# A change to a kernel

A Trainium2 kernel in raw Bass. Each change is traced through the code before it is run; then its result is given, and at the end why.

## The inputs

From the reference program:

~~~python
D_MODEL = 1024
BATCH = 1
SEQ = 512
DEPTH = 2
DEC_BATCH = 8
DEC_SEQ = 16
PAST_LEN = 512
CHUNK = 64
D_FF = 2816
N_HEADS = 8
N_KV_HEADS = 2
HEAD_DIM = 64
GROUP = N_HEADS // N_KV_HEADS
WINDOW = 128
WIN_CHUNKS = WINDOW // CHUNK
ATT_SCALE = HEAD_DIM ** -0.5
ATT_WIDTH = N_HEADS * HEAD_DIM
KV_WIDTH = N_KV_HEADS * HEAD_DIM
POOL_WIDTH = 256
POOL_WINDOWS = (2, 4, 8, 16)
N_POOL_GROUPS = 4
POOL_GROUP = POOL_WIDTH // N_POOL_GROUPS
POOL_HIST = 15
CONV_WIDTH = 256
CONV_K = 3
CONV_HIST = CONV_K - 1
N_BRANCH = 3
MIX_WIDTH = POOL_WIDTH + ATT_WIDTH + CONV_WIDTH
IN_WIDTH = POOL_WIDTH + ATT_WIDTH + 2 * KV_WIDTH + 3 * CONV_WIDTH + N_BRANCH * D_MODEL
N_NORMS = 6
RMS_EPS = 1e-6
kernel_name = "hybrid_streaming_pool_swa_conv_step"
_drawn_inputs = setup_inputs
def setup_inputs(seed: int = 0) -> dict:
    key = jax.random.key(seed)
    ks = jax.random.split(key, 24)
    f32 = jnp.float32
    def nrm(k, shape, scale):
        return jax.random.normal(k, shape, f32) * scale
    kv_rows = min(WINDOW, PAST_LEN)
    return {
        "x_prompt": nrm(ks[0], (BATCH, SEQ, D_MODEL), 1.0),
        "x_sample": nrm(ks[1], (DEC_BATCH, DEC_SEQ, D_MODEL), 1.0),
        "state_pool": nrm(ks[2], (DEPTH, DEC_BATCH, POOL_HIST, POOL_WIDTH), 1.0),
        "state_conv": nrm(ks[3], (DEPTH, DEC_BATCH, CONV_HIST, CONV_WIDTH), 1.0),
        "cache_k": nrm(ks[4], (DEPTH, DEC_BATCH, kv_rows, N_KV_HEADS, HEAD_DIM), 1.0),
        "cache_v": nrm(ks[5], (DEPTH, DEC_BATCH, kv_rows, N_KV_HEADS, HEAD_DIM), 1.0),
        "norm_g": 1.0 + nrm(ks[6], (DEPTH, N_NORMS, D_MODEL), 0.02),
        "ffn1_w_gate": nrm(ks[7], (DEPTH, D_MODEL, D_FF), D_MODEL ** -0.5),
        "ffn1_w_up": nrm(ks[8], (DEPTH, D_MODEL, D_FF), D_MODEL ** -0.5),
        "ffn1_w_down": nrm(ks[9], (DEPTH, D_FF, D_MODEL), D_FF ** -0.5),
        "w_in": nrm(ks[10], (DEPTH, D_MODEL, IN_WIDTH), D_MODEL ** -0.5),
        "b_gate": nrm(ks[11], (DEPTH, N_BRANCH * D_MODEL), 0.02),
        "w_pool": nrm(ks[12], (DEPTH, N_POOL_GROUPS, POOL_GROUP, POOL_GROUP), POOL_GROUP ** -0.5),
        "pool_scale": 1.0 + nrm(ks[13], (DEPTH, POOL_WIDTH), 0.02),
        "sinks": nrm(ks[14], (DEPTH, N_HEADS), 0.5),
        "w_conv": nrm(ks[15], (DEPTH, CONV_K, CONV_WIDTH), CONV_K ** -0.5),
        "w_branch": nrm(ks[16], (DEPTH, MIX_WIDTH, D_MODEL), POOL_WIDTH ** -0.5),
        "w_out": nrm(ks[17], (DEPTH, D_MODEL, D_MODEL), D_MODEL ** -0.5),
        "ffn2_w_gate": nrm(ks[18], (DEPTH, D_MODEL, D_FF), D_MODEL ** -0.5),
        "ffn2_w_up": nrm(ks[19], (DEPTH, D_MODEL, D_FF), D_MODEL ** -0.5),
        "ffn2_w_down": nrm(ks[20], (DEPTH, D_FF, D_MODEL), D_FF ** -0.5),
    }
def setup_inputs(seed=0):
    import zlib
    import numpy as np
    out = dict(_drawn_inputs(seed))
    spreads = {}
    factors = {'b_gate': 6.921, 'pool_scale': 4.25, 'sinks': 8.0}
    for name, (base, spread) in spreads.items():
        noise = np.random.default_rng([zlib.crc32(name.encode()), seed]).standard_normal(out[name].shape)
        drawn = base * np.exp(spread * noise) if base else spread * noise
        out[name] = __import__('jax').numpy.asarray(drawn.astype(out[name].dtype))
    for name, factor in factors.items():
        out[name] = (out[name] * factor).astype(out[name].dtype)
    return out
~~~

## The kernel

This version passes the check below. Parts that the changes do not touch are left out, as marked.

~~~python
from contextlib import ExitStack
import numpy as np
import concourse.bass as bass
import concourse.mybir as mybir
F32 = mybir.dt.float32
F32R = mybir.dt.float32r
ALU = mybir.AluOpType
ACT = mybir.ActivationFunctionType
AX = mybir.AxisListType.X
ds = bass.ds
P = 128
D = 1024
SEQ, DEC_B, DEC_T = 512, 8, 16
DEPTH = 2
NT = SEQ + DEC_B * DEC_T
HT = NT // 2
HP = SEQ - HT
KD = D // P
FF = 2816
NF = FF // P
FG = NF // 2
CHUNK, HD, NH, NKV = 64, 64, 8, 2
NG = NH // NKV
WIN = 128
# ... lines 25 to 31 left out
FFN_PAIRS = 2 * (FG + KD // 2)
# ... lines 33 to 35 left out
MIX_GROUPS = 4 * MIX_PROJ + 12 * KD + 2 * KD
GROUPS = 8 * FFN_PAIRS + MIX_GROUPS
FFN_PAIR0 = (0, FFN_PAIRS + MIX_PAIRS)
FFN_GROUP0 = (0, 4 * FFN_PAIRS + MIX_GROUPS)
MIX_PAIR0, MIX_GROUP0 = FFN_PAIRS, 4 * FFN_PAIRS
LOADS = 4
PC_G, PC_BG, PC_PS, PC_WC = 0, 48, 72, 74
# ... lines 43 to 53 stand in the diff
def trunk_kernel(nc, x_prompt, x_sample, state_pool, state_conv, cache_k, cache_v, norm_g, ffn1_w_gate,
                 ffn1_w_up, ffn1_w_down, w_in, b_gate, w_pool, pool_scale, sinks, w_conv, w_branch, w_out,
                 ffn2_w_gate, ffn2_w_up, ffn2_w_down, c_ident, c_ones, c_count,
# ... lines 57 to 59 left out
    with ctx:
# ... lines 61 to 68 left out
        def own(name, cols, dt=F32):
            return view(name, cols, take(4 * cols), dt)
        TB = 4 * NT
        at_h, at_x, at_mid, at_y = take(KD * TB), take(2 * KD * TB), take(24 * TB), take(KD * TB)
        h = view("h", KD * NT, at_h)
        x_hi = view("x_hi", KD * NT, at_x, F32R)
        x_lo = view("x_lo", KD * NT, at_x + KD * TB, F32R)
# ... lines 76 to 81 left out
        rows = view("rows", 5 * D, at_mid)
# ... lines 83 to 98 left out
        w_hi = [own(f"w_hi{s}", FG * P, F32R) for s in range(2)]
        w_lo = [own(f"w_lo{s}", FG * P, F32R) for s in range(2)]
# ... lines 101 to 103 left out
        up = [view(f"up{s}", HT, at_tmp + 4 * HT * (4 + s)) for s in range(2)]
        mid = [view(f"mid{s}", HT, at_tmp + 4 * HT * (6 + s)) for s in range(2)]
        sig = [view(f"sig{s}", HT, at_tmp + 4 * HT * (2 + s)) for s in range(6)]
        PB = 4 * (WIN + 1) + 4
        prob = [view(f"prob{s}", PB, at_tmp + 4 * PB * s) for s in range(3)]
# ... lines 109 to 117 stand in the diff
        assert 32 * P + 4 * PE_W <= 6 * 4 * HT
        inv_x = [own(f"inv_x{s}", HT) for s in range(2)]
        xv = [own(f"xv{s}", HT) for s in range(2)]
        k_s = own("k_s", DEC_B * KEYS_S)
        at_vs = take(4 * DEC_B * P)
# ... lines 123 to 126 left out
        prm_rows = view("prm_rows", DEPTH * P, at_kr)
# ... lines 128 to 132 left out
        wp_now = own("wp_now", 2 * P)
        ident, ones = own("ident", P), own("ones", P)
        count = own("count", 2 * 17)
        prm = own("prm", DEPTH * NPC)
        sink_p, sink_s = own("sink_p", DEPTH * 4), own("sink_s", DEPTH)
# ... lines 138 to 143 stand in the diff
        ps = ctx.enter_context(nc.psum_tensor("ps", [P, 8, 512], F32))
        BY, BX = (4, 5), (6, 7)
        def sem(name):
            return ctx.enter_context(nc.semaphore(name))
        raw_loaded = [sem("raw_loaded0"), sem("raw_loaded1")]
        w_hi_made = sem("w_hi_made")
        w_split = sem("w_split")
        group_done = sem("group_done")
        evac = sem("evac")
        silu_done = sem("silu_done")
        mid_made = sem("mid_made")
        mid_hi_made = sem("mid_hi_made")
# ... lines 156 to 164 stand in the diff
        sig_done = sem("sig_done")
        merged = sem("merged")
# ... lines 167 to 176 left out
        new_rows_made = sem("new_rows_made")
        d_made = sem("d_made")
# ... lines 179 to 189 stand in the diff
        class Own:
            def __init__(self, eng, sem_):
                self.eng, self.sem, self.base, self.n, self.outer = eng, sem_, 0, 0, []
            def inc(self, ins):
                ins.then_inc(self.sem, 1)
                self.n += 1
            def wait(self, back=0):
                self.eng.wait_ge(self.sem, self.base + self.n - back)
# ... lines 198 to 200 left out
            def end(self, times):
# ... lines 202 to 204 left out
        def tile(t, k, hf=None):
            return t[:, k * NT:(k + 1) * NT] if hf is None else t[:, k * NT + hf * HT:k * NT + hf * HT + HT]
        def at_tile(t, k, hf):
            return t[:, ds(k * NT + hf * HT, HT)]
        def bank(b, n=HT):
            return ps[:, b, 0:n]
# ... lines 211 to 222 left out
        def q_parts(j, hf):
            pr = q_t[:, 0:NG * SEQ].rearrange("p (c j t) -> p c j t", j=NG, t=CHUNK)[:, :, j]
            if hf == 0:
                return [(pr[:, 0:HT // CHUNK], slice(0, HT), HT // CHUNK)]
            sm = q_t[:, NG * SEQ:].rearrange("p (b j t) -> p b j t", j=NG, t=DEC_T)[:, :, j]
            return [(pr[:, HT // CHUNK:], slice(0, HP), HP // CHUNK), (sm, slice(HP, HT), DEC_B)]
        def cut(ap, sl, b):
            ap = ap[:, sl]
# ... lines 231 to 244 stand in the diff
            for hd in range(NH):
                out.append((sink_s[DEC_T * hd:DEC_T * hd + DEC_T, :],
                            sinks.rearrange("l h -> h l")[hd:hd + 1].to_broadcast([DEC_T, DEPTH])))
            for q in range(2):
                dst = wp[HD * q:HD * q + HD, :].rearrange("p (a q c) -> p a q c", q=2, c=HD)[:, :, q, :]
                out.append((dst, w_pool.rearrange("l (t q) c d -> q c (l t) d", q=2)[q]))
            return out
# ... lines 252 to 260 stand in the diff
                assert len(parts) == LOADS
                for dst, src in parts:
                    sp.dma_start(dst, src).then_inc(raw_loaded[slot], 16)
            def columns(w, l, row0, nk, col, slot):
                src = w[ds(l, 1)].rearrange("a (k p) c -> p (a k) c", p=P)[:, row0 // P:row0 // P + nk, :]
# ... lines 266 to 271 left out
            def q_columns(l, j, slot):
                src = w_in[ds(l, 1)].rearrange("a (k p) c -> p (a k) c", p=P)
# ... lines 274 to 280 left out
            def branch_rows(l, m, slot):
                src = w_branch[ds(l, 1)].rearrange("a r c -> (a r) c")[:, ds(m * P, P)]
# ... lines 283 to 290 left out
            def ffn(n, l, first):
                for g in range(2):
                    pair = l * PAIRS + FFN_PAIR0[n] + (FG + KD // 2) * g
                    with sp.Fori(1 if first and g == 0 else 0, FG) as f:
                        gate_up(pair + f, n, l, f + g * FG)
# ... lines 296 to 302 stand in the diff
                load(pair, 0, columns(w_in, l, 0, KD, COL_K, 0))
                load(pair, 1, columns(w_in, l, 0, KD, COL_V, 1))
# ... lines 305 to 321 left out
            for b in range(5):
                sp.wait_ge(out_act, b + 1)
                sp.wait_ge(out_dve, b + 1)
                dst = o_yp[0, b * P:(b + 1) * P, :] if b < 4 else o_ys.rearrange("b t d -> (b t) d")
                sp.dma_start(dst, rows[:, b * D:(b + 1) * D]).then_inc(y_stored, 16)
            sp.wait_ge(y_stored, 16 * 5)
        @block.tensor
        def _(pe):
            def dots(out, w, s, k0, x, ks, hf, first, last):
                xh, xl = x
                for n, (kw, kx) in enumerate(ks):
                    wh, wl = (t[s][:, kw * P:(kw + 1) * P] for t in (w_hi, w_lo))
                    pe.matmul(out, wh, tile(xh, kx, hf), start=first and n == 0, stop=False)
# ... lines 335 to 374 stand in the diff
                    g = l * GROUPS + FFN_GROUP0[n] + 4 * (FG + KD // 2) * fg
                    if fg == 0:
                        first_pair(pair, g, seam)
# ... lines 378 to 393 left out
            def turn(dst, src, n=P):
                return pe.transpose(dst, src, ident[0:n, 0:n])
            def att_scores(l, i):
                kind, c, w = steps_of(i)
                if i == 0:
                    pe.wait_ge(evac, l * GROUPS + MIX_GROUP0 + 12 + 4)
                    pe.wait_ge(turned_out, 4 * l + 4)
                if i >= 2:
                    pe.wait_ge(exp_in, l * ATT_STEPS + i - 1)
# ... lines 403 to 421 left out
            def att_turn(l, i):
                _, _, w = steps_of(i)
                pe.wait_ge(probs_made, l * ATT_STEPS + i + 1)
                if i >= 1:
                    pe.wait_ge(prob_t_made, l * ATT_STEPS + i)
                alone(pe)
                pr = prob[i % 3][:, 0:4 * (w + 1)].rearrange("p (a k) -> p a k", k=w + 1)
                for a in range(4):
                    mm = turn(ps[0:w, 6, a * P:a * P + P], pr[:, a, 0:w])
                mm.then_inc(probs_turned, 1)
            def att_values(l, i):
                kind, c, w = steps_of(i)
                pe.wait_ge(prob_t_made, l * ATT_STEPS + i + 1)
                if i >= 1:
                    pe.wait_ge(att_ready, l * ATT_STEPS + i)
                alone(pe)
                pt = prob_t[i % 2]
                for g in range(2):
                    hs = slice(HD * g, HD * g + HD)
                    if kind == "p":
                        mm = pe.matmul(ps[hs, 7, 0:2 * P], v_win[0:w, c * P + HD * g:c * P + HD * g + HD],
                                       pt[0:w, 2 * P * g:2 * P * g + 2 * P], start=True, stop=True)
                    else:
                        for j in range(4):
                            o = (c + j) * P + HD * g
                            mm = pe.matmul(ps[hs, 7, j * HD:j * HD + HD], v_s[0:w, o:o + HD],
                                           pt[0:w, j * P + HD * g:j * P + HD * g + HD], start=True, stop=True)
                mm.then_inc(att_done, 1)
            def mixer(l, seam):
                pair, g = l * PAIRS + MIX_PAIR0, l * GROUPS + MIX_GROUP0
                x = (x_hi, x_lo)
# ... lines 453 to 459 stand in the diff
                    turn(ps[:, 4, 240 + 16 * t:256 + 16 * t], sc_raw[0:16, t * P:t * P + P], 16)
                for t in range(4):
                    mm = turn(ps[:, 5, t * P:t * P + P], k_raw[:, t * P:t * P + P])
                mm.then_inc(turned, 1)
                group(pair + 1, g + 5, 1, 1, x, K8, 0)
                pe.wait_ge(evac, g + 8)
                alone(pe)
                for c in range(8):
                    lo, w = max(0, c - 1) * CHUNK, CHUNK if c == 0 else WIN
                    mm = turn(ps[0:w, 6 + c // 4, (c % 4) * P:(c % 4) * P + P], v_t[:, lo:lo + w])
                mm.then_inc(turned, 1)
# ... lines 471 to 475 left out
                turn(ps[:, 4, 2 * P:3 * P], v_t[:, SEQ:NT]).then_inc(turned, 1)
                group(pair + 2, g + 8, 0, 0, x, K8, 0)
                pe.wait_ge(turned_out, 4 * l + 2)
                for b in range(DEC_B):
                    mm = turn(ps[0:DEC_T, 6 + b // 4, (b % 4) * P:(b % 4) * P + P],
                              v_t[:, SEQ + DEC_T * b:SEQ + DEC_T * b + DEC_T])
                mm.then_inc(turned, 1)
# ... lines 483 to 485 left out
                for i in range(16):
# ... lines 487 to 492 left out
                    if i == 14:
                        pe.wait_ge(d_made, l + 1)
                        pe.wait_ge(att_ready, (l + 1) * ATT_STEPS)
                        for t in range(2):
                            for hf in range(2):
                                mm = pe.matmul(bank(4 + 2 * t + hf), wp_of(l, t), tile(d_pool, t, hf), start=True, stop=True)
# ... lines 499 to 506 left out
                for t in range(4):
                    mm = turn(ps[:, 5, t * P:t * P + P], new_rows[:, t * P:t * P + P])
                mm.then_inc(turned, 1)
                pe.wait_ge(att_ready, (l + 1) * ATT_STEPS)
# ... lines 511 to 524 left out
                for q in range(4):
                    if q % 2 == 0:
                        pe.wait_ge(mg_ready, 2 * KD * l + 2 * KD - 1 + q // 2)
                    group(po, go + q, q % 2, q, mg, K8, q // 2)
                with pe.Fori(1, KD // 2 - 1) as i:
                    pair_groups(po + i, go + 4 * i, mg, K8)
# ... lines 531 to 567 stand in the diff
            def stage(pair, s, nk, used):
                act.wait_ge(raw_loaded[s], 16 * LOADS * (pair + 1))
                if used is not None:
                    act.wait_ge(group_done, used)
                act.activation(w_hi[s][:, 0:nk * P], raw[s][:, 0:nk * P], ACT.Copy).then_inc(w_hi_made, 1)
            def square(src, q, waits):
                pos, base_q = q
                for s_, v in waits:
                    act.wait_ge(s_, v)
                act.wait_ge(sq_added, base_q + pos + 1)
                if waits:
                    alone(act)
                act.activation(sq[pos % 2][:, :], src, ACT.Square).then_inc(sq_made, 1)
            def x_tile(j, n, gl, gn, base_q, pos):
                k, hf = j % KD, j // KD
                act.wait_ge(h_ready, 16 * n + j + 1)
# ... lines 584 to 611 stand in the diff
                    g = l * GROUPS + FFN_GROUP0[n] + 4 * (FG + KD // 2) * fg
                    unit = l * 8 * FG + n * 4 * FG + fg * 2 * FG
                    def hidden(f, nk):
                        pf, gf, uf = pair + f, g + 4 * f, unit + 2 * f
                        act.wait_ge(evac, gf + 5)
# ... lines 617 to 619 left out
                        act.activation(at_tile(mid_hi, f, 0), mid[0][:, :], ACT.Copy).then_inc(mid_hi_made, 1)
                        stage(pf + 1, 0, nk, gf + 3)
                        act.wait_ge(evac, gf + 7)
# ... lines 623 to 626 left out
                        act.activation(at_tile(mid_hi, f, 1), mid[1][:, :], ACT.Copy).then_inc(mid_hi_made, 1)
# ... lines 628 to 643 left out
            def copy(dst, src):
                return act.activation(dst, src, ACT.Copy)
# ... lines 646 to 765 left out
                return (d3[:, :, t0:t0 + 4 * DEC_T].rearrange("p j (b t) -> p b j t", b=4),
                        ps[:, 7, 0:2 * P].rearrange("p (b j t) -> p b j t", b=4, j=NG))
# ... lines 768 to 799 stand in the diff
                act.dma_start(sc_raw[0:16, :], state_conv[ds(l, 1)].rearrange("a b t c -> (a b t) c")).then_inc(state_in, 16)
                ck = cache_k[ds(l, 1), :, CHUNK:].rearrange("a (i e) r h d -> (a e) r i (h d)", e=2)
                for e in range(2):
                    act.dma_start(k_raw[CHUNK * e:CHUNK * e + CHUNK, :].rearrange("p (i c) -> p i c", c=P), ck[e]).then_inc(state_in, 16)
                act.dma_start(v_s[DEC_T:KEYS_S, :].rearrange("p (b c) -> p b c", c=P),
                              cache_v[ds(l, 1), :, CHUNK:].rearrange("a b r h d -> r (a b) (h d)")).then_inc(state_in, 16)
# ... lines 806 to 810 left out
                ffn(1, l, 3 * l + 2, (l + 1) % DEPTH, 0)
                act.wait_ge(stored, 16 * STORES * (l + 1))
# ... lines 813 to 819 stand in the diff
            def stage(pair, s, nk):
# ... lines 821 to 848 stand in the diff
                if add:
                    dve.wait_ge(evac, g + q + 4)
                    dve.tensor_tensor(dst, bank(q), dst, ALU.add).then_inc(evac, 1)
# ... lines 852 to 877 stand in the diff
                    g = l * GROUPS + FFN_GROUP0[n] + 4 * (FG + KD // 2) * fg
                    unit = l * 8 * FG + n * 4 * FG + fg * 2 * FG
                    def hidden(f, nk, first=False):
# ... lines 881 to 887 stand in the diff
                                stage(pf + 1, 0, nk)
                            dve.wait_ge(group_done, gf + 2 * hf + 2)
                            dve.tensor_tensor(up[hf][:, :], bank(2 * hf + 1), inv_x[hf][:, :], ALU.mult).then_inc(evac, 1)
                            if hf == 1:
                                stage(pf + 1, 1, nk)
                            dve.wait_ge(evac, gf + 2 * hf + 6)
                            dve.wait_ge(silu_done, uf + hf + 1)
                            dve.wait_ge(mid_split, uf + hf + 1)
                            dve.tensor_tensor(mid[hf][:, :], silu[hf][:, :], up[hf][:, :], ALU.mult).then_inc(mid_made, 1)
# ... lines 897 to 933 left out
            def soften_b(l, i):
# ... lines 935 to 940 left out
                own_.wait()
                dve.tensor_tensor(e3[:, :, 0:w], e3[:, :, 0:w],
                                  rden[:, :].rearrange("p (a o) -> p a o", o=1).to_broadcast([P, 4, w]),
                                  ALU.mult).then_inc(probs_made, 1)
            def att_low(l, t):
# ... lines 946 to 952 left out
                dve.wait_ge(att_hi, l * ATT_STEPS + t + 1)
                src = ps[:, 7, 0:2 * P]
                srcs = [src.rearrange("p (j t) -> p j t", j=NG)] if kind == "p" else \
                    [src[:, HD * b:HD * b + HD].rearrange("p (j t) -> p j t", j=NG) for b in range(4)]
                for lo, hi, s_ in zip(v(br_lo), v(br_hi), srcs):
                    ins = dve.tensor_tensor(lo, s_, f32(hi), ALU.subtract)
                ins.then_inc(att_ready, 1)
# ... lines 960 to 963 left out
            def pool_low(l):
                for q in range(4):
                    t, hf = q // 2, q % 2
                    dve.wait_ge(pool_hi, 4 * l + q + 1)
                    dve.scalar_tensor_tensor(out=tile(br_lo, t, hf), in0=bank(4 + 2 * t + hf), scalar=pcol(l, PC_PS + t),
                                             in1=f32(tile(br_hi, t, hf)), op0=ALU.mult, op1=ALU.subtract).then_inc(pool_ready, 1)
            def mixer(l, sm):
# ... lines 971 to 977 stand in the diff
                    if pq == 0:
                        ins = take_scaled((k_t, v_t)[q % 2][:, hf * HT:hf * HT + HT], q, hf)
                    else:
                        for dst, sl, b in q_parts(2 * (pq - 1) + q % 2, hf):
                            ins = take_scaled(dst, q, hf, sl, b)
                    ins.then_inc(evac, 1)
# ... lines 984 to 986 left out
                for i in range(16):
# ... lines 988 to 997 left out
                    dve.wait_ge(group_done, gi + 1)
                    if i < 4:
                        for dst, sl, b in ext_parts(p_ext, q % 2, PH, PE_W, hf):
                            ins = take_scaled(dst, q, hf, sl, b)
                        ins.then_inc(evac, 1)
                    elif i < 12 and q % 2 == 0:
                        take_scaled(xv[hf][:, :], q, hf).then_inc(evac, 1)
                    elif i < 12:
                        own_.inc(take_scaled(tb[hf][:, :], q, hf))
                        own_.wait()
                        dve.wait_ge(evac, gi + 4)
                        for dst, sl, b in ext_parts(c_ext, (i - 4) // 4, CH_, CE_W, hf):
                            ins = dve.tensor_tensor(dst, cut(tb[hf], sl, b), cut(xv[hf], sl, b), ALU.mult)
# ... lines 1011 to 1087 left out
            dve.memset(eps1[:, :], EPS)
            dve.memset(eps4[:, :], 4 * EPS)
# ... lines 1090 to 1107 stand in the diff
                mixer(l, 3 * l + 1)
                ffn(1, l, 3 * l + 2, (l + 1) % DEPTH, 0)
# ... lines 1110 to 1116 stand in the diff
            def add_square(acc, q, pos):
                pool.wait_ge(sq_made, q + pos + 1)
# ... lines 1119 to 1125 stand in the diff
                q = SQUARES * (n + 1)
                for i, (what, j) in enumerate(SEAM_SQ):
                    add_square(acc_y[j // 2] if what == "y" else acc_x[j // KD], q, 12 + i)
                clear(acc_y[0], 4 * (n + 1))
# ... lines 1130 to 1132 left out
                own_.wait()
# ... lines 1134 to 1146 left out
            def mixer(l, sm):
# ... lines 1148 to 1152 left out
                own_.wait()
                pool.wait_ge(turned_out, 4 * l + 1)
                pool.wait_ge(evac, g + 12 + 8)
# ... lines 1156 to 1253 left out
~~~

## The check

Each version is built for the chip and then run in the instruction-level simulator with its race detector on. The run must end, and the outputs must be finite and agree with the reference within bounds. A version can fail by a data race, a semaphore race, a deadlock, NaN or inf, wrong values, a read of memory that it has not written, or a refusal by the build. The simulator fills memory that was never written with NaN and refuses most reads of bytes that still belong to an earlier tile. The race detector takes semaphore waits and drains, with what follows from them, as order. Queue order serves between TensorE's matmuls and transposes, except in the row-tile case below; on another engine it does not order a compute instruction's write after an earlier compute instruction's read, whatever the distance. It also counts as data races, when nothing orders them, two engines on one PSUM bank and 32-partition quadrant, reads included; two matmuls from different row tiles of one tiling mode into one bank and quadrant; and two Pool instructions in which different Q7 cores both read or both write the same 16 partitions, the cores being counted from each operand's start partition. A wait on an engine's compute instruction covers its earlier compute instructions. Most reads of SBUF or PSUM bytes last written under another tensor's name are refused, padding included.

## Change 1, to the kernel above

~~~diff
--- before.py
+++ after.py
@@ -43,11 +43,12 @@
 NPC = 80
 PE_W, CE_W = PH + SEQ + DEC_B * (PH + DEC_T), CH_ + SEQ + DEC_B * (CH_ + DEC_T)
 ATT_STEPS = SEQ // CHUNK + 2
-STATS = 4
+ST = 4
+SP_ = HT // ST
 KV_STORES = 2 + 2 * DEC_B
 STORES = 4 + 2 * DEC_B
-CONST_DMAS = 3 + DEPTH * 4 + 2 + DEC_B + 2
-DVE_STEPS = 3 * 16 + 4 * ATT_STEPS + 4 + 2 * KD
+CONST_DMAS = 1 + 2 + DEC_B + 2
+DVE_STEPS = 3 * 20 + 4 * ATT_STEPS + 4 + 2 * KD
 POOL_STEPS = 3 * 4 + 3 + 8 + 2 + 6
 SQUARES = 32
 SEAM_SQ = [("y", 0), ("y", 1), ("y", 2), ("x", 0), ("x", 1), ("x", 2), ("y", 3)] + [("x", j) for j in range(3, 16)]
@@ -109,9 +110,9 @@
         prob_t = [view(f"prob_t{s}", 4 * P, at_tmp + 12 * PB + 16 * P * s) for s in range(2)]
         assert 12 * PB + 32 * P <= 8 * 4 * HT + 256
         at_seam = take(12 * 4 * HT)
-        sq, root, inv_y, acc_y, acc_x, tb = (
+        sq, diag, low, acc_y, acc_x, tb = (
             [view(f"{n}{s}", HT, at_seam + 4 * HT * (2 * i + s)) for s in range(2)]
-            for i, n in enumerate(("sq", "root", "inv_y", "acc_y", "acc_x", "tb")))
+            for i, n in enumerate(("sq", "diag", "low", "acc_y", "acc_x", "tb")))
         tb.append(own("tb2", HT))
         v_win = view("v_win", 8 * P, at_seam)
         win_v = view("win_v", PE_W, at_seam + 32 * P)
@@ -138,6 +139,7 @@
         sink_s4 = own("sink_s4", DEPTH * 4)
         row_max, neg, den, rden = own("row_max", 4), own("neg", 4), own("den", 4), own("rden", 4)
         wc_now = own("wc_now", 6)
+        root, inv = own("root", 4 * ST), own("inv", 4 * ST)
         eps1, eps4 = own("eps1", 1), own("eps4", 1)
         assert cursor[0] <= nc.sbuf_usable_end, (cursor[0], nc.sbuf_usable_end)
         ctx.enter_context(nc.sbuf_tensor("arena", [P, (cursor[0] - nc.sbuf_base) // 4 - 1], F32))
@@ -156,9 +158,11 @@
         mid_split = sem("mid_split")
         sq_made = sem("sq_made")
         sq_added = sem("sq_added")
-        stat_done = sem("stat_done")
+        sum_done = sem("sum_done")
         root_made = sem("root_made")
         inv_made = sem("inv_made")
+        spread_done = sem("spread_done")
+        inv_x_made = sem("inv_x_made")
         h_ready = sem("h_ready")
         x_hi_made = sem("x_hi_made")
         x_ready = sem("x_ready")
@@ -179,11 +183,12 @@
         z_made = sem("z_made")
         pool_done, pool_hi, pool_ready = sem("pool_done"), sem("pool_hi"), sem("pool_ready")
         conv_made, conv_hi, conv_ready = sem("conv_made"), sem("conv_hi"), sem("conv_ready")
-        state_in, const_in, x_in = sem("state_in"), sem("const_in"), sem("x_in")
+        state_in, const_in, ident_in, prm_in = sem("state_in"), sem("const_in"), sem("ident_in"), sem("prm_in")
+        x_in = [sem(f"x_in{b}") for b in range(5)]
         stored, kv_stored, y_stored = sem("stored"), sem("kv_stored"), sem("y_stored")
         zeroed, consts_made = sem("zeroed"), sem("consts_made")
         passed = sem("passed")
-        x_turned, x_copied = sem("x_turned"), sem("x_copied")
+        x_turned, prm_turned = sem("x_turned"), sem("prm_turned")
         out_turned, out_act, out_dve = sem("out_turned"), sem("out_act"), sem("out_dve")
         def alone(eng):
             eng.sem_inc(passed, 1)
@@ -231,14 +236,17 @@
             return ap if b is None else ap.rearrange("p (b t) -> p b t", b=b)
         def steps_of(i):
             return ("p", i, CHUNK if i == 0 else WIN) if i < SEQ // CHUNK else ("s", 4 * (i - SEQ // CHUNK), KEYS_S)
-        def const_loads():
-            out = [(ident[:, :], c_ident), (ones[:, :], c_ones), (count[:, :], c_count)]
+        def prm_loads():
+            out = []
             for l in range(DEPTH):
                 dst = prm_rows[:, l * P:(l + 1) * P]
                 out += [(dst[PC_G:PC_BG], norm_g[l].rearrange("n (k p) -> (n k) p", p=P)),
                         (dst[PC_BG:PC_PS], b_gate[l].rearrange("(k p) -> k p", p=P)),
                         (dst[PC_PS:PC_WC], pool_scale[l].rearrange("(k p) -> k p", p=P)),
                         (dst[PC_WC:NPC], w_conv[l].rearrange("j (k p) -> (j k) p", p=P))]
+            return out
+        def const_loads():
+            out = [(count[:, :], c_count)]
             for e in range(2):
                 out.append((sink_p[HD * e:HD * e + HD, :].rearrange("p (l a) -> p l a", l=DEPTH),
                             sinks.rearrange("l (a e) -> e l a", e=2)[e:e + 1].to_broadcast([HD, DEPTH, 4])))
@@ -252,9 +260,9 @@
         block = ctx.enter_context(nc.Block())
         @block.sync
         def _(sp):
-            for b in range(4):
-                sp.dma_start(rows[:, b * D:(b + 1) * D], x_prompt[0, b * P:(b + 1) * P, :]).then_inc(x_in, 16)
-            sp.dma_start(rows[:, 4 * D:5 * D], x_sample.rearrange("b t d -> (b t) d")).then_inc(x_in, 16)
+            def x_rows(b):
+                src = x_prompt[0, b * P:(b + 1) * P, :] if b < 4 else x_sample.rearrange("b t d -> (b t) d")
+                sp.dma_start(rows[:, b * D:(b + 1) * D], src).then_inc(x_in[b], 16)
             def load(pair, slot, parts):
                 sp.wait_ge(w_split, 2 * pair + slot + 1)
                 alone(sp)
@@ -296,7 +304,11 @@
                     with sp.Fori(0, KD // 2) as i:
                         for s in range(2):
                             load(pair + FG + i, s, columns(w_ffn[n][2], l, g * FG * P, FG, (2 * i + s) * P, s))
+            for b in range(3):
+                x_rows(b)
             gate_up(0, 0, 0, 0)
+            for b in range(3, 5):
+                x_rows(b)
             with sp.Fori(0, DEPTH) as l:
                 ffn(0, l, True)
                 pair = l * PAIRS + MIX_PAIR0
@@ -335,40 +347,67 @@
                     pe.matmul(out, wh, tile(xl, kx, hf), start=False, stop=False)
                     mm = pe.matmul(out, wl, tile(xh, kx, hf), start=False, stop=last and n == len(ks) - 1)
                 return mm
-            def stat(acc, b, squares):
+            def sums(acc, b, squares):
                 pe.wait_ge(sq_added, squares)
-                pe.matmul(bank(b), ones[:, :], acc[:, :], start=True, stop=True).then_inc(stat_done, 1)
-            def group(pair, g, s, b, x, ks, hf, ready=None, insert=None):
+                for c in range(ST):
+                    mm = pe.matmul(ps[0:SP_, b, c:c + 1], acc[:, c * SP_:(c + 1) * SP_], ones[:, 0:1], start=True, stop=True)
+                mm.then_inc(sum_done, 1)
+            def spread(b, index):
+                pe.wait_ge(inv_made, index + 1)
+                pe.matmul(bank(b), ones[0:SP_, :], diag[index % 2][0:SP_, :], start=True, stop=True).then_inc(spread_done, 1)
+            def group(pair, g, s, b, x, ks, hf, inserts=()):
                 pe.wait_ge(w_split, 2 * pair + s + 3)
                 pe.wait_ge(evac, g + 1)
-                cuts = [ks[i:i + 1] for i in range(len(ks))] if ready is not None else [ks[:4], ks[4:]]
-                if insert is None and ready is None:
-                    cuts = [ks]
-                for i, part in enumerate(cuts):
-                    if ready is not None:
-                        pe.wait_ge(ready[0], ready[1] + i)
-                    mm = dots(bank(b), (w_hi, w_lo), s, 0, x, part, hf, i == 0, i == len(cuts) - 1)
-                    if insert is not None and i == (3 if ready is not None else 0):
-                        insert()
-                mm.then_inc(group_done, 1)
+                cuts = [0] + [n for n, _ in inserts] + [len(ks)]
+                for i, (a, z) in enumerate(zip(cuts, cuts[1:])):
+                    if z > a:
+                        mm = dots(bank(b), (w_hi, w_lo), s, 0, x, ks[a:z], hf, a == 0, z == len(ks))
+                        if z == len(ks):
+                            mm.then_inc(group_done, 1)
+                    if i < len(inserts):
+                        inserts[i][1]()
             K8 = [(k, k) for k in range(KD)]
             KF = [(k, k) for k in range(FG)]
-            def pair_groups(pair, g, x, ks, ready=None, inserts=(None,) * 4):
+            def pair_groups(pair, g, x, ks):
                 for q in range(4):
-                    hf = q // 2
-                    rd = None if ready is None else ready[hf] if q % 2 == 0 else None
-                    group(pair, g + q, q % 2, q, x, ks, hf, rd, inserts[q])
+                    group(pair, g + q, q % 2, q, x, ks, q // 2)
             def first_pair(pair, g, n):
-                base_sq = SQUARES * n + 2
-                pair_groups(pair, g, (x_hi, x_lo), K8,
-                            ready=((x_ready, 16 * n + 1), (x_ready, 16 * n + 9)),
-                            inserts=(lambda: stat(acc_y[1], BY[1], base_sq + 19),
-                                     lambda: stat(acc_x[0], BX[0], base_sq + 24),
-                                     None,
-                                     lambda: stat(acc_x[1], BX[1], base_sq + 32)))
+                sq0 = SQUARES * n + 2
+                stands = {
+                    (0, "hi", 0, 5): lambda: sums(acc_y[1], BY[1], sq0 + 19),
+                    (0, "hi", 1, 5): lambda: spread(BY[1], 4 * n + 1),
+                    (0, "lo", 0, 0): lambda: sums(acc_x[0], BX[0], sq0 + 24),
+                    (1, "hi", 0, 1): lambda: spread(BX[0], 4 * n + 2),
+                    (1, "lo", 0, 0): lambda: sums(acc_x[1], BX[1], sq0 + 32),
+                }
+                for hf in range(2):
+                    for part in ("hi", "lo"):
+                        for s in range(2):
+                            out = bank(2 * hf + s)
+                            if part == "hi":
+                                pe.wait_ge(w_split, 2 * pair + s + 3)
+                                pe.wait_ge(evac, g + 2 * hf + s + 1)
+                            for k in range(KD):
+                                if (hf, part, s, k) in stands:
+                                    stands[hf, part, s, k]()
+                                wh, wl = (t[s][:, k * P:(k + 1) * P] for t in (w_hi, w_lo))
+                                if part == "hi":
+                                    if s == 0:
+                                        pe.wait_ge(x_hi_made, 16 * n + 8 * hf + k + 1)
+                                    pe.matmul(out, wh, tile(x_hi, k, hf), start=k == 0, stop=False)
+                                    pe.matmul(out, wl, tile(x_hi, k, hf), start=False, stop=False)
+                                else:
+                                    if s == 0:
+                                        pe.wait_ge(x_ready, 16 * n + 8 * hf + k + 1)
+                                    mm = pe.matmul(out, wh, tile(x_lo, k, hf), start=False, stop=k == KD - 1)
+                            if part == "lo":
+                                mm.then_inc(group_done, 1)
+                spread(BX[1], 4 * n + 3)
             def last_pair(pair, g, n, x, ks):
-                pair_groups(pair, g, x, ks,
-                            inserts=(None, None, lambda: stat(acc_y[0], BY[0], SQUARES * (n + 1) + 2 + 14), None))
+                for q in range(4):
+                    group(pair, g + q, q % 2, q, x, ks, q // 2, () if q != 2 else (
+                        (5, lambda: sums(acc_y[0], BY[0], SQUARES * (n + 1) + 2 + 14)),
+                        (min(len(ks), 9), lambda: spread(BY[0], 4 * (n + 1)))))
             def ffn(n, l, seam):
                 for fg in range(2):
                     pair = l * PAIRS + FFN_PAIR0[n] + (FG + KD // 2) * fg
@@ -453,7 +492,7 @@
                 first_pair(pair, g, seam)
                 group(pair + 1, g + 4, 0, 0, x, K8, 0)
                 pe.wait_ge(state_in, 80 * l + 80)
-                pe.wait_ge(root_made, 4 * seam + 4)
+                pe.wait_ge(inv_x_made, 2 * seam + 2)
                 for t in range(2):
                     turn(ps[:, 4, 120 * t:120 * t + 120], sp_raw[0:120, t * P:t * P + P], 120)
                 for t in range(2):
@@ -531,37 +570,50 @@
                 last_pair(po + KD // 2 - 1, go + 2 * KD - 4, seam, mg, K8)
             def wp_of(l, t):
                 return wp_now[:, t * P:(t + 1) * P]
-            pe.wait_ge(const_in, CONST_DMAS * 16)
-            pe.nop().then_inc(stat_done, 1)
+            pe.nop().then_inc(sum_done, 1)
+            pe.nop().then_inc(spread_done, 1)
+            pe.wait_ge(ident_in, 32)
+            pe.wait_ge(prm_in, 16 * 4 * DEPTH)
             for t in range(DEPTH):
-                mm = turn(ps[:, 0, t * NPC:t * NPC + NPC], prm_rows[0:NPC, t * P:t * P + P], NPC)
-            mm.then_inc(x_turned, 1)
-            pe.wait_ge(x_in, 16 * 5)
-            for k in range(KD):
-                if k >= 3:
-                    pe.wait_ge(x_copied, 2 * k - 4)
-                for b in range(5):
-                    mm = turn(ps[:, 2 + 2 * (k % 3) + b // 4, (b % 4) * P:(b % 4) * P + P], rows[:, b * D + k * P:b * D + k * P + P])
-                mm.then_inc(x_turned, 1)
-            pe.wait_ge(x_copied, 2 * KD)
+                mm = turn(ps[:, t, 384:384 + NPC], prm_rows[0:NPC, t * P:t * P + P], NPC)
+            mm.then_inc(prm_turned, 1)
+            for bs, waits in (((0, 1, 2), False), ((3, 4), True)):
+                for b in bs:
+                    pe.wait_ge(x_in[b], 16)
+                for k in range(KD):
+                    if waits:
+                        pe.wait_ge(h_ready, k + 1)
+                    for n, b in enumerate(bs):
+                        mm = turn(ps[:, k, n * P:(n + 1) * P], rows[:, b * D + k * P:b * D + k * P + P])
+                    mm.then_inc(x_turned, 1)
+            pe.wait_ge(h_ready, 2 * KD)
             pe.wait_ge(zeroed, 1)
             with pe.Fori(0, DEPTH) as l:
                 ffn(0, l, 3 * l)
                 mixer(l, 3 * l + 1)
                 ffn(1, l, 3 * l + 2)
-            end = SQUARES * 3 * DEPTH + 2
-            stat(acc_y[1], BY[1], end + 19)
-            stat(acc_x[0], BX[0], end + 24)
-            stat(acc_x[1], BX[1], end + 32)
-            pe.wait_ge(root_made, 4 * 3 * DEPTH + 4)
-            pe.wait_ge(h_ready, 16 * (3 * DEPTH + 1))
-            for b in range(5):
-                if b >= 4:
-                    pe.wait_ge(out_act, b - 3)
-                    pe.wait_ge(out_dve, b - 3)
+            def out_rows(b):
+                if b >= 3:
+                    pe.wait_ge(out_act, b - 2)
+                    pe.wait_ge(out_dve, b - 2)
                 for k in range(KD):
-                    mm = turn(ps[:, 2 * (b % 4) + k // 4, (k % 4) * P:(k % 4) * P + P], h[:, k * NT + b * P:k * NT + b * P + P])
+                    mm = turn(ps[:, (0, 2, 6)[b % 3] + k // 4, (k % 4) * P:(k % 4) * P + P],
+                              h[:, k * NT + b * P:k * NT + b * P + P])
                 mm.then_inc(out_turned, 1)
+            last = 3 * DEPTH
+            sums(acc_y[1], BY[1], SQUARES * last + 2 + 19)
+            spread(BY[1], 4 * last + 1)
+            sums(acc_x[0], BX[0], SQUARES * last + 2 + 24)
+            spread(BX[0], 4 * last + 2)
+            pe.wait_ge(evac, 4 + DEPTH * GROUPS)
+            out_rows(0)
+            out_rows(1)
+            pe.wait_ge(h_ready, 16 * (last + 1))
+            sums(acc_x[1], BX[1], SQUARES * last + 2 + 32)
+            spread(BX[1], 4 * last + 3)
+            pe.wait_ge(inv_x_made, 2 * last + 2)
+            for b in range(2, 5):
+                out_rows(b)
         @block.scalar
         def _(act):
             own_ = Own(act, act_step)
@@ -584,28 +636,35 @@
                 alone(act)
                 act.activation(tile(x_hi, k, hf), tile(h, k, hf), ACT.Copy, scale=gcol(gl, gn, k)).then_inc(x_hi_made, 1)
                 square(tile(h, k, hf), (pos, base_q), ())
-            def roots(b, hf, s_index, four):
-                act.wait_ge(stat_done, s_index + 1)
-                act.activation(root[hf][:, :], bank(b), ACT.Sqrt, scale=(4.0 if four else 1.0) / D,
-                               bias=(eps4 if four else eps1)[:, 0:1]).then_inc(root_made, 1)
+            def roots(b, n, r, four):
+                act.wait_ge(sum_done, 4 * (n + 1) + r + 1)
+                act.activation(root[0:SP_, ST * r:ST * r + ST], ps[0:SP_, b, 0:ST], ACT.Sqrt,
+                               scale=(4.0 if four else 1.0) / D,
+                               bias=(eps4 if four else eps1)[0:SP_, 0:1]).then_inc(root_made, 1)
+            def keep_inv_x(hf, n):
+                act.wait_ge(spread_done, 4 * (n + 1) + 2 + hf + 1)
+                act.activation(inv_x[hf][:, :], bank(BX[hf]), ACT.Copy).then_inc(inv_x_made, 1)
             def seam(n, y, pair, g, four, gl, gn):
                 base_q = SQUARES * (n + 1)
                 pos = 12
                 for what, j in SEAM_SQ:
                     if what == "y":
                         if j == 2:
-                            roots(BY[0], 0, 4 * (n + 1), four)
+                            roots(BY[0], n, 0, four)
                             stage(pair + 1, 0, KD, g + 3)
                         square(tile(y, KD - 2 + j % 2, j // 2), (pos, base_q), ((evac, g + j + 5),))
                         if j == 3:
                             stage(pair + 1, 1, KD, g + 4)
                     else:
                         if j == 8:
-                            roots(BY[1], 1, 4 * (n + 1) + 1, four)
+                            roots(BY[1], n, 1, four)
+                            roots(BX[0], n, 2, False)
+                        if j == 12:
+                            keep_inv_x(0, n)
                         x_tile(j, n + 1, gl, gn, base_q, pos)
                     pos += 1
-                roots(BX[0], 0, 4 * (n + 1) + 2, False)
-                roots(BX[1], 1, 4 * (n + 1) + 3, False)
+                roots(BX[1], n, 3, False)
+                keep_inv_x(1, n)
             def ffn(n, l, sm, gl, gn):
                 for fg in range(2):
                     pair = l * PAIRS + FFN_PAIR0[n] + (FG + KD // 2) * fg
@@ -768,32 +827,33 @@
             def conv_round(l, q):
                 act.wait_ge(conv_made, 4 * l + q + 1)
                 copy(tile(br_hi, 6 + q % 2, q // 2), xv[q % 2][:, :]).then_inc(conv_hi, 1)
-            n_const = 0
-            for dst, src in const_loads():
+            for dst, src in ((ident, c_ident), (ones, c_ones)):
+                act.dma_start(dst[:, :], src).then_inc(ident_in, 16)
+            for dst, src in prm_loads():
+                act.dma_start(dst, src).then_inc(prm_in, 16)
+            loads = const_loads()
+            assert len(loads) == CONST_DMAS
+            for dst, src in loads:
                 act.dma_start(dst, src, allow_slow_non_contiguous=True).then_inc(const_in, 16)
-                n_const += 1
-            assert n_const == CONST_DMAS
-            act.wait_ge(const_in, 16 * CONST_DMAS)
-            act.wait_ge(zeroed, 1)
-            act.wait_ge(x_turned, 1)
-            copy(prm[:, :], ps[:, 0, 0:DEPTH * NPC]).then_inc(consts_made, 1)
-            for k in range(KD):
-                act.wait_ge(x_turned, k + 2)
-                b0 = 2 + 2 * (k % 3)
-                copy(h[:, k * NT:k * NT + 512], ps[:, b0, :]).then_inc(x_copied, 1)
-                copy(h[:, k * NT + 512:(k + 1) * NT], ps[:, b0 + 1, 0:NT - 512]).then_inc(x_copied, 1)
-            act.wait_ge(consts_made, 1)
-            act.wait_ge(x_copied, 2 * KD)
-            act.nop().then_inc(h_ready, 16)
             act.nop().then_inc(sq_made, 16)
             act.nop().then_inc(root_made, 2)
             act.nop().then_inc(sig_done, 2)
-            stage(0, 0, KD, None)
-            stage(0, 1, KD, None)
+            act.wait_ge(prm_turned, 1)
+            for t in range(DEPTH):
+                ins = copy(prm[:, t * NPC:(t + 1) * NPC], ps[:, t, 384:384 + NPC])
+            ins.then_inc(consts_made, 1)
+            act.wait_ge(consts_made, 1)
             for j in range(16):
                 x_tile(j, 0, 0, 0, 0, 16 + j)
-            roots(BX[0], 0, 2, False)
-            roots(BX[1], 1, 3, False)
+                if j == 3:
+                    stage(0, 0, KD, None)
+                    stage(0, 1, KD, None)
+            act.wait_ge(zeroed, 1)
+            roots(BX[0], -1, 2, False)
+            keep_inv_x(0, -1)
+            roots(BX[1], -1, 3, False)
+            keep_inv_x(1, -1)
+            act.wait_ge(const_in, 16 * CONST_DMAS)
             with act.Fori(0, DEPTH) as l:
                 own_.loop(l, 1)
                 act.dma_start(sp_raw[0:120, :], state_pool[ds(l, 1)].rearrange("a b t c -> (a b t) c")).then_inc(state_in, 16)
@@ -813,7 +873,7 @@
                 own_.end(DEPTH)
             for b in range(5):
                 act.wait_ge(out_turned, b + 1)
-                copy(rows[:, b * D:b * D + 512], ps[:, 2 * (b % 4), :]).then_inc(out_act, 1)
+                copy(rows[:, b * D:b * D + 512], ps[:, (0, 2, 6)[b % 3], :]).then_inc(out_act, 1)
         @block.vector
         def _(dve):
             own_ = Own(dve, dve_step)
@@ -821,28 +881,33 @@
                 dve.wait_ge(w_hi_made, 2 * pair + s + 1)
                 dve.tensor_tensor(w_lo[s][:, 0:nk * P], raw[s][:, 0:nk * P], f32(w_hi[s][:, 0:nk * P]),
                                   ALU.subtract).then_inc(w_split, 1)
-            def inverse(dst, hf, s_index):
-                dve.wait_ge(root_made, s_index + 1)
-                dve.reciprocal(dst[hf][:, :], root[hf][:, :]).then_inc(inv_made, 1)
+            def inverse(n, r):
+                a = inv[0:SP_, ST * r:ST * r + ST]
+                dve.wait_ge(root_made, 4 * (n + 1) + r + 1)
+                own_.inc(dve.reciprocal(a, root[0:SP_, ST * r:ST * r + ST]))
+                own_.wait()
+                dve.tensor_tensor(diag[r % 2][0:SP_, :].rearrange("p (c t) -> p c t", c=ST),
+                                  ident[0:SP_, 0:SP_].rearrange("p (o t) -> p o t", o=1).to_broadcast([SP_, ST, SP_]),
+                                  a.rearrange("p (c o) -> p c o", o=1).to_broadcast([SP_, ST, SP_]),
+                                  ALU.mult).then_inc(inv_made, 1)
             def x_low(j, n, gl, gn):
                 k, hf = j % KD, j // KD
                 dve.wait_ge(x_hi_made, 16 * n + j + 1)
                 dve.scalar_tensor_tensor(out=tile(x_lo, k, hf), in0=tile(h, k, hf), scalar=gcol(gl, gn, k),
                                          in1=f32(tile(x_hi, k, hf)), op0=ALU.mult, op1=ALU.subtract).then_inc(x_ready, 1)
-            def x_chain(js, n, y, pl, pn, gl, gn):
+            def new_h(js, n, y, pl, pn):
                 def times_inv(j):
-                    own_.inc(dve.tensor_tensor(tb[j % 3][:, :], tile(y, j % KD, j // KD), inv_y[j // KD][:, :], ALU.mult))
+                    own_.inc(dve.tensor_tensor(tb[j % 3][:, :], tile(y, j % KD, j // KD), bank(BY[j // KD]), ALU.mult))
                 times_inv(js[0])
                 for i, j in enumerate(js):
                     if i + 1 < len(js):
+                        if i >= 1:
+                            dve.wait_ge(h_ready, 16 * n + j)
                         times_inv(js[i + 1])
                     own_.wait(1 if i + 1 < len(js) else 0)
                     k, hf = j % KD, j // KD
                     dve.scalar_tensor_tensor(out=tile(h, k, hf), in0=tb[j % 3][:, :], scalar=gcol(pl, pn, k),
                                              in1=tile(h, k, hf), op0=ALU.mult, op1=ALU.add).then_inc(h_ready, 1)
-                    if i >= 1:
-                        x_low(js[i - 1], n, gl, gn)
-                x_low(js[-1], n, gl, gn)
             def take_y(y, i, q, g, add):
                 dve.wait_ge(group_done, g + q + 1)
                 dst = at_tile(y, 2 * i + q % 2, q // 2)
@@ -852,26 +917,33 @@
                 else:
                     dve.tensor_copy(dst, bank(q)).then_inc(evac, 1)
             def seam(n, y, add, pair, g, pl, pn, gl, gn):
-                a = (n + 1, y, pl, pn, gl, gn)
+                def lows(js):
+                    for j in js:
+                        x_low(j, n + 1, gl, gn)
+                a = (n + 1, y, pl, pn)
                 take_y(y, KD // 2 - 1, 0, g, add)
                 take_y(y, KD // 2 - 1, 1, g, add)
-                inverse(inv_y, 0, 4 * (n + 1))
+                inverse(n, 0)
                 take_y(y, KD // 2 - 1, 2, g, add)
                 stage(pair + 1, 0, KD)
-                dve.wait_ge(inv_made, 4 * (n + 1) + 1)
-                x_chain(range(0, 3), *a)
+                dve.wait_ge(spread_done, 4 * (n + 1) + 1)
+                dve.wait_ge(evac, g + 7)
+                new_h(range(0, 3), *a)
                 take_y(y, KD // 2 - 1, 3, g, add)
                 stage(pair + 1, 1, KD)
+                new_h(range(3, 8), *a)
+                inverse(n, 1)
+                lows(range(0, 8))
+                inverse(n, 2)
+                dve.wait_ge(spread_done, 4 * (n + 1) + 2)
                 dve.wait_ge(evac, g + 8)
-                x_chain(range(3, 8), *a)
-                inverse(inv_y, 1, 4 * (n + 1) + 1)
-                dve.wait_ge(inv_made, 4 * (n + 1) + 2)
-                x_chain(range(8, 16), *a)
-                inverse(inv_x, 0, 4 * (n + 1) + 2)
-                dve.wait_ge(inv_made, 4 * (n + 1) + 3)
-            def second_inverse(n):
-                inverse(inv_x, 1, 4 * (n + 1) + 3)
-                dve.wait_ge(inv_made, 4 * (n + 1) + 4)
+                new_h(range(8, 16), *a)
+                lows(range(8, 12))
+                inverse(n, 3)
+                lows(range(12, 16))
+                dve.wait_ge(inv_x_made, 2 * (n + 1) + 1)
+            def second_half(n):
+                dve.wait_ge(inv_x_made, 2 * (n + 1) + 2)
             def ffn(n, l, sm, gl, gn):
                 for fg in range(2):
                     pair = l * PAIRS + FFN_PAIR0[n] + (FG + KD // 2) * fg
@@ -881,7 +953,7 @@
                         pf, gf, uf = pair + f, g + 4 * f, unit + 2 * f
                         for hf in range(2):
                             if hf == 1 and first:
-                                second_inverse(sm - 1)
+                                second_half(sm - 1)
                             dve.wait_ge(group_done, gf + 2 * hf + 1)
                             dve.tensor_tensor(scaled[hf][:, :], bank(2 * hf), inv_x[hf][:, :], ALU.mult).then_inc(evac, 1)
                             if hf == 1:
@@ -971,7 +1043,7 @@
                 pair, g = l * PAIRS + MIX_PAIR0, l * GROUPS + MIX_GROUP0
                 for i in range(12):
                     if i == 2:
-                        second_inverse(sm - 1)
+                        second_half(sm - 1)
                     pq, q = i // 4, i % 4
                     hf = q // 2
                     dve.wait_ge(group_done, g + i + 1)
@@ -1090,18 +1162,30 @@
             dve.nop().then_inc(w_split, 2)
             dve.nop().then_inc(evac, 4)
             dve.nop().then_inc(inv_made, 2)
+            for d in diag:
+                dve.memset(d[:, :], 0.0)
+            for k in range(KD):
+                dve.wait_ge(x_turned, k + 1)
+                dve.tensor_copy(h[:, k * NT:k * NT + 3 * P], ps[:, k, 0:3 * P]).then_inc(h_ready, 1)
+            for j in range(4):
+                x_low(j, 0, 0, 0)
+            stage(0, 0, KD)
+            stage(0, 1, KD)
+            for j in range(4, 8):
+                x_low(j, 0, 0, 0)
+            for k in range(KD):
+                dve.wait_ge(x_turned, KD + k + 1)
+                dve.tensor_copy(h[:, k * NT + 3 * P:(k + 1) * NT], ps[:, k, 0:2 * P]).then_inc(h_ready, 1)
             dve.wait_ge(const_in, 16 * CONST_DMAS)
             for q in range(4):
                 ins = dve.tensor_copy(sink_s4[:, :].rearrange("p (l a) -> p l a", a=4)[:, :, q], sink_s[:, :])
             ins.then_inc(zeroed, 1)
-            dve.wait_ge(zeroed, 1)
-            stage(0, 0, KD)
-            stage(0, 1, KD)
-            dve.wait_ge(h_ready, 16)
-            for j in range(16):
+            dve.wait_ge(ident_in, 32)
+            for j in range(8, 16):
                 x_low(j, 0, 0, 0)
-            inverse(inv_x, 0, 2)
-            dve.wait_ge(inv_made, 3)
+            inverse(-1, 2)
+            inverse(-1, 3)
+            dve.wait_ge(inv_x_made, 1)
             with dve.Fori(0, DEPTH) as l:
                 own_.loop(l, DVE_STEPS)
                 ffn(0, l, 3 * l, l, 2)
@@ -1110,7 +1194,7 @@
                 own_.end(DEPTH)
             for b in range(5):
                 dve.wait_ge(out_turned, b + 1)
-                dve.tensor_copy(rows[:, b * D + 512:(b + 1) * D], ps[:, 2 * (b % 4) + 1, :]).then_inc(out_dve, 1)
+                dve.tensor_copy(rows[:, b * D + 512:(b + 1) * D], ps[:, (0, 2, 6)[b % 3] + 1, :]).then_inc(out_dve, 1)
         @block.gpsimd
         def _(pool):
             own_ = Own(pool, pool_step)
@@ -1119,7 +1203,7 @@
                 pool.wait_ge(sq_added, q + pos + 2)
                 pool.tensor_tensor(acc[:, :], acc[:, :], sq[pos % 2][:, :], ALU.add).then_inc(sq_added, 1)
             def clear(acc, s_index):
-                pool.wait_ge(stat_done, s_index + 1)
+                pool.wait_ge(sum_done, s_index + 1)
                 alone(pool)
                 own_.inc(pool.memset(acc[:, :], 0.0))
             def seam(n):
~~~

### Trace

1. Hunks in order.
- Constants: `ST`=4, `SP_`=80, `CONST_DMAS`=13, `DVE_STEPS` uses 3*20.
- Seam views `root`, `inv_y` become `diag`, `low`; new small `root`, `inv`.
- Semaphores: `sum_done`, `spread_done`, `inv_x_made`, `ident_in`, `prm_in`, `x_in[0..4]`, `prm_turned`; `x_copied` goes.
- Loads split into `prm_loads` and `const_loads`; SP loads `rows` in two batches.
- PE: `sums`/`spread` on banks 4 to 7, new `first_pair`, `last_pair`; the mixer waits on `inv_x_made`.
- PE prologue: prm transposes into banks 0,1 columns 384:464; x transposes into bank k; epilogue banks (0,2,6).
- ACT: `roots`, `keep_inv_x`, new prologue.
- DVE: `inverse` builds `diag`, `new_h` reads `bank(BY[..])`, prologue copies into `h`; epilogue banks.
- Pool: `clear` waits on `sum_done`.

2. Counts. NT=640, HT=320, HP=192. `const_loads`: 1 + 2 + NH (8) + 2 = 13, equal to `CONST_DMAS`. `prm_loads` gives 8 DMAs; PE waits `16 * 4 * DEPTH`=128. `ident_in` 32 for two DMAs. DVE own steps per seam: 16 `times_inv` plus 4 `inverse` = 20. All agree.

3. Prologue, banks 0 and 1. PE writes `ps[:, t, 384:384 + NPC]` for t=0,1 and increments `prm_turned`. It then waits only on `x_in[0..2]`; for the first batch `waits` is False, so `turn(ps[:, k, n * P:(n + 1) * P], ...)` writes bank 0 columns 0:384 at k=0 and bank 1 at k=1, on all 128 partitions.
ACT does `act.wait_ge(prm_turned, 1)` and then `copy(prm[...], ps[:, t, 384:384 + NPC])`, reading banks 0 and 1 on all partitions, and increments `consts_made`.
Does any wait place PE's x transposes after that copy? PE's waits between the prm transposes and k=0 are the three `x_in[b]`, raised by SP's DMAs, which are issued at the top of the SP block with no wait. Does any wait place the copy after the transposes? ACT's only wait before it is `prm_turned` at 1, raised before them. Neither order exists. The columns are disjoint, but the Trainium skill's page "PSUM — Partial Sum Buffer" states that two engines on one bank and quadrant collide even on disjoint columns, and the check counts this as a data race. PE writing bank 0 and ACT reading bank 0 are unordered on every schedule.

4. The same banks against DVE. `dve.tensor_copy(h[...], ps[:, k, 0:3 * P])` at k=0 waits only on `x_turned` at 1; before it stand memsets and nops (lines 1011 to 1087 are left out). ACT's copy from bank 0 is not behind `h_ready` either: its first `h_ready` wait is in `x_tile`, after the copy. ACT read and DVE read of banks 0,1 are a second unordered pair. The removed block had prm in bank 0, x in banks 2 to 7, and ACT as the sole reader, so neither pair existed.

5. `h_ready` in the prologue. First-batch copy k raises it to k+1 and writes tokens 0:384, which covers half 0 (0:320). `x_tile(j)` waits j+1: for j=0..7 that is copy j. For j=8+k it is second-batch copy k, writing 384:640; 320:384 came earlier. PE's second batch waits `h_ready` k+1 before rewriting bank k, which is DVE's read of it. `pe.wait_ge(h_ready, 2 * KD)` frees all banks for the loop.

6. Deadlock in the prologue? ACT: `x_tile` 0..3, stages, then 4..15. DVE: eight copies, `x_low` 0..3 (needs `x_hi_made` 4), stages (`w_hi_made` 1,2), `x_low` 4..7, second copies. ACT's j=8 needs `h_ready` 9, which DVE gives after `x_low(7)`, needing only `x_hi_made` 8. PE's second batch needs `h_ready` up to 8. No cycle. `zeroed` is raised by DVE before `x_low(8)` and awaited by ACT after j=15.

7. Statistic chain at n=0. `sum_done` and `spread_done` start at 1. In `first_pair`: sums of `acc_y[1]` makes 2; `spread(BY[1], 1)` waits `inv_made` 2, met by the nop, makes `spread_done` 2; sums of `acc_x[0]` makes 3. `roots(BX[0], -1, 2)` waits 0+2+1=3, raising `root_made` from 2 to 3. `inverse(-1, 2)` waits 3, gives `inv_made` 3; `spread(BX[0], 2)` waits 3, makes 3; `keep_inv_x(0, -1)` waits 3. For r=3 all values are 4. The numbers line up.
Cycle test: `spread(BX[0])` stands at half 1, k=1, needing `inverse(-1, 2)`, behind `x_low(15)` and so `x_hi_made` 16, which ACT gives without PE matmuls. `roots` needs the sums at half 0, issued earlier on PE.

8. `diag`. The memsets carry no increment, and `spread(BY[1], 1)` reads `diag[1]` after a wait met by the earlier nop. PE has however waited on `h_ready` from DVE's later copies, and a wait on an engine's compute instruction covers its earlier compute instructions, so the read is ordered. `inverse(-1, 3)` rewrites `diag[1]`: it waits `root_made` 4, behind `sum_done` 4, a matmul later than that spread; covered. Operands: `ps[0:80, b, c:c+1]` with an 80-column stationary slice and one moving column; `spread` contracts 80 partitions into 320 columns, within a bank. `times_inv` takes one PSUM input, which is legal.

9. Loop seam, n=0. `sums(acc_y[0])` makes 5; `roots(BY[0], 0, 0)` waits 5; `inverse(0, 0)` gives 5; `spread(BY[0], 4)` waits 5, so it rewrites bank 4 after ACT's read. DVE waits `spread_done` 5 before `new_h`. Is DVE's `inverse(n, 0)` reachable? It follows `take_y` 0 and 1 and needs the sums inside group 2, issued before the spread. It is. Sums into bank 5 of the next `first_pair` and bank 6 wait on `sq_added`; the earlier users of those banks in the mixer lie partly in lines left out.

10. Epilogue, last=6. `out_rows(0)`, `(1)` use banks 0 to 3 after `evac`. They read `h` tokens 0:256; `sums(acc_x[0])` waited for squares of the half-0 `x_tile`s, which waited on `h_ready`, so `h` is final. `out_rows(2)` writes banks 6,7 after `inv_x_made` 14, ACT's last read of bank 7. b=3 reuses banks 0,1 after `out_act`, `out_dve` at 1; b=4 banks 2,3 after 2. ACT reads the even bank, DVE the odd one. Closed by those waits.

11. Space grows by 128 bytes per partition for `root` and `inv`; the total cannot be formed from the printed lines.

12. Weighing. The counts, the statistic chain and the epilogue close. Steps 3 and 4 leave banks 0 and 1 shared in the prologue among PE writes, ACT's prm copy and DVE's copies, with no wait relating them. This lack of order holds on every schedule and is met before the layer loop starts. No build refusal follows from the printed lines. The forecast is a data race on PSUM bank 0.

Verdict before the run: it fails with a data race (chance of passing: 5 in 100).

### Result

The version failed with a data race.

~~~text
PsumBankConflict: PSUM bank conflict (core 0): Activation READ(ps) and the earlier PE WRITE(ps) both use PSUM bank 0, partitions 0-31, and nothing orders them: the earlier instruction is PE instruction #28 and engine Activation is only synchronized with PE instructions through #2.
Prior Instruction I-1318 :  PE Matmult out=[dt.float32@ps_set+128:[[4096, 128], [1, 128]]] in=[dt.float32@ident_124_set:[[128, 128], [1, 128]], dt.float32@rows_58_set+4096:[[5120, 128], [1, 128]]] start_tensor_calc=True stop_tensor_calc=True is_transpose=True tile_size=(128, 128) tile_position=(0, 0)  update:S[x_turned]++1
Current Instruction I-6022 : ACT Activation wait:S[prm_turned]>=1 out=[dt.float32@prm_127_set:[[160, 128], [1, 80]]] in=[dt.float32@ps_set+384:[[4096, 128], [1, 80]], 0, 1, 0] func=ActivationFunctionType.Copy 
~~~

## Trying a fix

Step 3 found this fault, and step 4 its second pair with DVE. PE Matmult #28 into bank 0 is the later x transpose; the ACT read waits only on `prm_turned` at 1 and knows PE only through #2. PE must wait for `consts_made` before its first x transpose.

~~~diff
--- before.py
+++ after.py
@@ -578,4 +578,5 @@
                 mm = turn(ps[:, t, 384:384 + NPC], prm_rows[0:NPC, t * P:t * P + P], NPC)
             mm.then_inc(prm_turned, 1)
+            pe.wait_ge(consts_made, 1)
             for bs, waits in (((0, 1, 2), False), ((3, 4), True)):
                 for b in bs:
~~~

The last prm copy raises `consts_made`, covering both ACT reads. PE then writes banks 0 and 1 behind them, and DVE follows through `x_turned`. ACT needs only `prm_turned` for those copies, so no cycle appears. No count or space changes. The message came from a built, running version, so the space assertion held. A fault first met in the layer loop or in left-out mixer lines remains the main risk. Chance of passing: 77 in 100.

The patched version passed the check.

The pass confirms that the wait orders PE's x transposes behind ACT's prm copies, on the simulator; the patched version was not run on a chip. The patch cures the fault, and the change's bank layout stays. It gives up the overlap of those copies with the x transposes. The k=0 transposes, which need only bank 0, also wait for the t=1 copy.

## Why change 1 failed

The rule comes from the message and from the Trainium skill's page "PSUM — Partial Sum Buffer": two engines on one bank and quadrant collide even on disjoint columns. Before the change, `prm` had bank 0 to itself among these transposes and x used banks 2 to 7.

By that page, a chip on which the two overlap raises `PSUM_COLLISION`, and the read may return wrong `prm` values.

The trace in hindsight. Step 3 decided it. It named the first batch, while the message names the second batch's k=0 write, which reads `rows` at 4·D and so has b=4. Step 5 checked that write only against DVE's read; the wait that step 3 found missing would have ordered both batches. Step 12 put the gap too broadly: `x_turned` and `h_ready` do order PE's x transposes with DVE's copies, and `prm_turned` orders the prm transposes before ACT's copies. What was missing was an order between ACT's prm copies and the x transposes and DVE copies on those banks.

The second fault, step 4's ACT and DVE reads of banks 0 and 1, was not reported. The patched version does not have it, because PE raises `x_turned` only after its wait on `consts_made`.

Step 9 rested partly on left-out lines, and step 11 formed no total. The patched version differs by one wait, and its pass settles those doubts for the check.

To carry over. When a change packs a second result into spare columns of a PSUM bank, list every engine that touches that bank. For each two accesses by different engines to one quadrant of it, reads and later rewrites included, find a wait or a chain of waits that orders them. Disjoint columns give two engines no protection within one bank and quadrant.
